# A change to a kernel

A Trainium2 kernel in raw Bass. Each change is traced through the code before it is run; then its result is given, and at the end why.

## The inputs

From the reference program:

~~~python
D_MODEL = 1024
BATCH = 1
SEQ = 1024
DEPTH = 1
DEC_BATCH = 8
DEC_SEQ = 4
PAST_LEN = 1024
PAGE_SIZE = 128
A_HEAD_DIM = 64
A_WIDTH = D_MODEL // 2
A_HEADS = A_WIDTH // A_HEAD_DIM
A_GROUPS = 2
A_HPG = A_HEADS // A_GROUPS
A_STATE = 64
A_CONV = 4
A_CONV_DIM = A_WIDTH + 2 * A_GROUPS * A_STATE
A_CHUNK = 128
B_CH = 16
B_WIDTH = D_MODEL // 2
B_GROUPS = B_WIDTH // B_CH
B_STATE = 64
C_HEAD_DIM = 64
C_WIDTH = D_MODEL // 2
C_HEADS = C_WIDTH // C_HEAD_DIM
C_KV_HEADS = 2
C_GQA = C_HEADS // C_KV_HEADS
C_KV_WIDTH = C_KV_HEADS * C_HEAD_DIM
WINDOW = 128
REL_BUCKETS = 32
REL_MAX_DIST = 128
D_FF = -(-8 * D_MODEL // (3 * 256)) * 256
N_BRANCH = 3
EPS = 1e-6
OFF_Z = 0
OFF_XBC = OFF_Z + A_WIDTH
OFF_DT = OFF_XBC + A_CONV_DIM
OFF_U = OFF_DT + A_HEADS
OFF_Q = OFF_U + B_WIDTH
OFF_K = OFF_Q + C_WIDTH
OFF_V = OFF_K + C_KV_WIDTH
OFF_GATE = OFF_V + C_KV_WIDTH
IN_COLS = OFF_GATE + N_BRANCH * D_MODEL
kernel_name = 'hybrid_ssd_s5_swa_step'
~~~

The reference program's inputs, by name, type and shape:

~~~text
x_prompt: float32 [1, 1024, 1024]
x_sample: float32 [8, 4, 1024]
state_ssd: float32 [1, 8, 8, 64, 64]
state_conv: float32 [1, 8, 3, 768]
state_s5_re: float32 [1, 8, 32, 64]
state_s5_im: float32 [1, 8, 32, 64]
cache_k: float32 [1, 8, 128, 2, 64]
cache_v: float32 [1, 8, 128, 2, 64]
norm1_w: float32 [1, 1024]
w_in: float32 [1, 1024, 5640]
conv_w: float32 [1, 4, 768]
conv_b: float32 [1, 768]
ssd_a_log: float32 [1, 8]
ssd_dt_bias: float32 [1, 8]
ssd_d: float32 [1, 8]
ssd_norm_w: float32 [1, 512]
s5_lam_re: float32 [1, 32, 64]
s5_lam_im: float32 [1, 32, 64]
s5_log_dt: float32 [1, 32]
s5_b_re: float32 [1, 32, 64, 16]
s5_b_im: float32 [1, 32, 64, 16]
s5_c_re: float32 [1, 32, 16, 64]
s5_c_im: float32 [1, 32, 16, 64]
s5_d: float32 [1, 32, 16]
s5_w_glu: float32 [1, 512, 1024]
attn_sinks: float32 [1, 8]
w_br_a: float32 [1, 512, 1024]
w_br_b: float32 [1, 512, 1024]
w_br_c: float32 [1, 512, 1024]
w_out: float32 [1, 1024, 1024]
norm2_w: float32 [1, 1024]
w_ffn_up: float32 [1, 1024, 5632]
w_ffn_down: float32 [1, 2816, 1024]
rel_bias: float32 [32, 8]
final_norm_w: float32 [1024]
~~~

## The kernel

This version passes the check below. Parts that the changes do not touch are left out, as marked.

~~~python
from contextlib import ExitStack
import math
import numpy as np
import concourse.bass as bass
from concourse import mybir
F32 = mybir.dt.float32
F32R = mybir.dt.float32r
BF16 = mybir.dt.bfloat16
ACT = mybir.ActivationFunctionType
ALU = mybir.AluOpType
AX = mybir.AxisListType
P = 128
D = 1024
SEQ = 1024
NSEQ, DSEQ = 8, 4
SMP = NSEQ * DSEQ
T = SEQ + SMP
KD = D // P
NBLK = SEQ // P
SUB = 8
CH = SEQ // SUB
CB = P // SUB
# ... lines 23 to 26 left out
CHUNKS = [(0, 384), (384, 384), (768, T - 768)]
NEG = -1e30
NBUCKET = 32
# ... lines 30 to 34 left out
UNIT0, TILE0, TILE_END = {}, {}, []
_u = _m = 0
for _name, _n, _per in STAGES:
    UNIT0[_name], TILE0[_name] = _u, _m
    for _ in range(_n):
        _m += _per
        _u += 1
        TILE_END.append(_m)
# ... lines 43 to 51 stand in the diff
    nf = np.maximum(n, 1).astype(np.float32)
    large = exact + (np.log(nf / np.float32(exact)) / np.float32(math.log(128 / exact))
                     * np.float32(NBUCKET - exact)).astype(np.int32)
    return np.where(n < exact, n, np.minimum(large, NBUCKET - 1))
PCOL = {}
def _fields():
    at = 0
# ... lines 59 to 66 left out
NPAR = _fields()
def shape_constants():
# ... lines 69 to 76 left out
    c["ones"] = np.ones((P, P))
    c["mask"] = np.where(c["tri"] > 0, 0.0, NEG)
    tri_s = ((bs[:, None] == bs[None, :]) & (ts[:, None] <= ts[None, :])).astype(np.float64)
# ... lines 80 to 94 stand in the diff
    hot[NBUCKET] = np.where(ok, 0.0, NEG)
    return c, hot
def build(nc, io):
    NG = 32
    NP = NG // 2
    UC = CH + 1 + 2 * NSEQ
    YC = CH + 1 + NSEQ
    top = ExitStack()
    ps_all = top.enter_context(nc.psum_tensor("ps", [P, 8, 512], F32))
    acc = [ps_all[:, n, :] for n in range(3)]
    bank = [ps_all[:, n, :] for n in range(8)]
    def sb(stack, name, shape, dt=F32):
        return stack.enter_context(nc.sbuf_tensor(name, shape, dt))
    def sem(name):
        return top.enter_context(nc.semaphore(name))
    HH = sb(top, "HH", [P, KD, T], F32R)
    HL = sb(top, "HL", [P, KD, T], F32R)
    WRAW = sb(top, "WRAW", [P, 2, 1024])
    WH = sb(top, "WH", [P, 2, 1024], F32R)
    WL = sb(top, "WL", [P, 2, 1024], F32R)
    GT = sb(top, "GT", [P, T])
    PRM = sb(top, "PRM", [P, NPAR])
    IDB = sb(top, "IDB", [P, P], BF16)
    MASKB = sb(top, "MASKB", [P, P], BF16)
    MASKSB = sb(top, "MASKSB", [SMP, SMP], BF16)
    ZERO = sb(top, "ZERO", [P, 1])
    RC = sb(top, "RC", [P, NBLK + 1])
    def prm(name, a=0, n=None):
        at, width = PCOL[name]
        return PRM[:, at + a:at + (width if n is None else a + n)]
    IDENT = prm("ident")
    ps5 = ExitStack()
# ... lines 127 to 145 stand in the diff
    OFF_re = sb(p1, "OFF_re", [P, NP, P])
    OFF_im = sb(p1, "OFF_im", [P, NP, P])
    STT = sb(p1, "STT", [P, 2, NP, P])
    KT = sb(p1, "KT", [P, NG, SUB, 16])
    U = sb(p1, "U", [P, NG, UC])
# ... lines 151 to 161 left out
    p1 = ExitStack()
    KTS = sb(p1, "KTS", [P, SUB, NG, 16])
    p1.close()
    p1 = ExitStack()
# ... lines 166 to 171 left out
    PU = sb(p2, "PU", [P, 8, T])
    PX = sb(p2, "PX", [P, 12, T])
    pc = ExitStack()
    pdt = ExitStack()
    DTT = sb(pdt, "DTT", [P, 10, 9, 8])
# ... lines 177 to 189 left out
    L = sb(pd, "L", [P, 8, P])
# ... lines 191 to 213 left out
    MT = PX[:, 10, 0:2 * 384].rearrange("p (a c) -> p a c", a=2)
# ... lines 215 to 234 left out
    def dma_sem(name):
        return sem("dma_" + name)
# ... lines 237 to 239 left out
    bsscr = nc.dram_tensor("bias_s_scratch", (8, BW_S), F32, kind="Internal").ap()
    N_OUT_TOTAL = 11 + 3 * KD
    LF = L[0:SMP, :, :].rearrange("p a b -> p (a b)")
    LS = LF[:, 0:512].rearrange("p (i h q) -> p i h q", i=2, h=8)
# ... lines 244 to 250 left out
    def softplus_and_cumsum(dve, do, sync, tt, ts, stt):
# ... lines 252 to 281 left out
        do(stt(f(5), f(5), 2.0, f(1), ALU.mult, ALU.add))
        sync()
# ... lines 284 to 289 stand in the diff
    acc_done = [sem(f"acc_done{n}") for n in range(3)]
    acc_free = [sem(f"acc_free{n}") for n in range(3)]
    sq_done, sq_used = sem("square_done"), sem("square_added")
# ... lines 293 to 298 stand in the diff
    kt_zero, tap_mm, tap_ev, s_kt = sem("kt_zeroed"), sem("taps_done"), sem("taps_evicted"), dma_sem("kt_shifted")
    stt_mm, stt_ev = sem("stt_transposed"), sem("stt_evicted")
# ... lines 301 to 319 left out
    s_bias = [dma_sem(f"bias_loaded{i}") for i in range(2)]
# ... lines 321 to 323 left out
    tp_mm, pt_ok, pv_mm, yc_ok = sem("probs_transposed"), sem("pt_ready"), sem("pv_done"), sem("y_c_ready")
    s_ks, ks_ok, s_vc, vn_mm, vn_ok = (dma_sem("k_cache"), sem("k_all_ready"), dma_sem("v_cache"),
# ... lines 326 to 332 stand in the diff
    rc_ok, rs_all = sem("rstd_by_token"), sem("rstd_spread")
    chain, row_tile = sem("dve_chain"), sem("row_tile_done")
    cn_sq, cn_add, cn_sum = sem("late_square_done"), sem("late_square_added"), sem("chunk_sum_done")
    cn_root, cn_rc, cn_rs = sem("chunk_root_done"), sem("chunk_rstd"), sem("chunk_rstd_spread")
# ... lines 337 to 343 stand in the diff
    def as_steps(a, n0, nb):
        return a[:, 0:SEQ].rearrange("p (s n c) -> p n s c", s=SUB, c=CB)[:, n0:n0 + nb]
    def as_blocks(a, nb):
# ... lines 347 to 354 stand in the diff
        def wait(eng, k):
            for n in range(3):
# ... lines 357 to 364 stand in the diff
             weight="norm2", stage="out"),
# ... lines 366 to 372 stand in the diff
        m = NORMS[q]
        for k in range(m["tiles"]):
            g = SQ_BASE[q] + k
            m["source_ready"](nc.scalar, k)
            if k >= 2:
                nc.scalar.wait_ge(sq_used, g - 1)
            nc.scalar.activation(m["sq"][k % 2][:], m["src"](k), ACT.Square).then_inc(sq_done, 1)
            if beside is not None:
# ... lines 381 to 392 stand in the diff
        g = SQ_BASE[q] + k
        dve.wait_ge(sq_done, g + 1)
        if k == 0:
            dve.tensor_copy(m["acc"][:], m["sq"][0][:]).then_inc(sq_used, 1)
        else:
            dve.wait_ge(sq_used, g)
            dve.tensor_tensor(m["acc"][:], m["acc"][:], m["sq"][k % 2][:], ALU.add).then_inc(sq_used, 1)
    def norm_sum_dve(q, first=0):
# ... lines 401 to 409 stand in the diff
        return bank[7 - n % 2][:, 496 + 4 * n:500 + 4 * n]
    def chunk_spread_at(n):
        return bank[6 + n % 2]
    def chunk_squares_act(q, n):
        m = NORMS[q]
        c0, w = CHUNKS[n]
        t0 = TILE0[m["stage"]]
        for k in LATE:
            nc.scalar.wait_ge(acc_free[n], t0 + k + 1)
# ... lines 419 to 421 left out
    def chunk_root_act(q, n):
        nc.scalar.wait_ge(cn_sum, 3 * (q - 2) + n + 1)
        parts = [(P, 3 * n, 3 * n + 3)] if n < 2 else [(P, 6, 8), (SMP, 8, 9)]
        for rows, a, b in parts:
            nc.scalar.activation(RC[0:rows, a:b], chunk_sums_at(n)[0:rows, a - 3 * n:b - 3 * n], ACT.Sqrt,
                                 bias=prm("eps")[0:rows], scale=1.0 / D).then_inc(cn_root, 1)
    def chunk_add_dve(q, n):
        m, dve = NORMS[q], nc.vector
        c0, w = CHUNKS[n]
# ... lines 431 to 442 left out
            dve.tensor_tensor(m["acc"][:, c0:c0 + w], m["acc"][:, c0:c0 + w], m["sq"][k % 2][:, c0:c0 + w],
                              ALU.add).then_inc(cn_add, 1)
    def chunk_recip_dve(q, n):
        dve = nc.vector
        dve.wait_ge(cn_root, 4 * (q - 2) + (n + 1 if n < 2 else 4))
        parts = [(P, 3 * n, 3 * n + 3)] if n < 2 else [(P, 6, 8), (SMP, 8, 9)]
        for rows, a, b in parts:
# ... lines 450 to 454 left out
            last = nc.tensor.matmul(chunk_sums_at(n)[0:w, j - 3 * n:j - 3 * n + 1], NORMS[q]["acc"][:, P * j:P * j + w],
                                    prm("ones", 0, 1), start=True, stop=True)
        last.then_inc(cn_sum, 1)
    def chunk_spread_pe(q, n):
# ... lines 459 to 465 left out
        last.then_inc(cn_rs, 1)
    def norm_sum_pe(q):
        m = NORMS[q]
        nc.tensor.wait_ge(sq_used, SQ_BASE[q] + m["tiles"])
        for j in range(NBLK + 1):
            w = P if j < NBLK else SMP
# ... lines 472 to 478 stand in the diff
                                    IDENT[0:w, 0:w], start=True, stop=True)
            if j % 3 == 2:
                last.then_inc(rs_all, 1)
    def pool_low(q, i):
        return q == 2 and i % 3 == 1
    def low_wait(eng, q, i):
        by_pool = sum(pool_low(q, x) for x in range(i + 1))
        eng.wait_ge(h_lo, HF_BASE[q] + i + 1 - by_pool)
        if by_pool:
            eng.wait_ge(h_lo_pool, by_pool)
    def norm_low_dve(q, i):
# ... lines 490 to 493 left out
        c0, w = CHUNKS[n]
        dve.wait_ge(h_hi, b + i + 1)
        dve.tensor_tensor(HL[:, k, c0:c0 + w], m["hf"][i % len(m["hf"])][:, 0:w], HH[:, k, c0:c0 + w].bitcast(F32),
                          ALU.subtract).then_inc(h_lo, 1)
    def norm_split_dve(q, i0=0, i1=3 * KD):
        m, dve = NORMS[q], nc.vector
        slots = len(m["hf"])
# ... lines 501 to 512 stand in the diff
                                     root, ALU.mult, ALU.mult).then_inc(hf_done, 1)
            if i >= 1:
                norm_low_dve(q, i - 1)
        if i1 == 3 * KD:
            norm_low_dve(q, i1 - 1)
    def norm_split_act(q, beside=None, i0=0, i1=3 * KD):
        m, b = NORMS[q], HF_BASE[q]
        for i in range(i0, i1):
            n, k = divmod(i, KD)
            c0, w = CHUNKS[n]
            nc.scalar.wait_ge(hf_done, b + i + 1)
            nc.scalar.copy(HH[:, k, c0:c0 + w], m["hf"][i % len(m["hf"])][:, 0:w]).then_inc(h_hi, 1)
            if beside is not None:
                beside(i)
    def y_dst(j):
        return PX[:, j, :] if j < 4 else PU[:, j - 4, :]
    ATTN_STEPS = [*range(NBLK), None, *range(NBLK, 2 * NBLK)]
    NSTEP = len(ATTN_STEPS)
# ... lines 531 to 558 stand in the diff
        sp.dma_start(WRAW[:, 0, :], io["w"][UNITS - 1]).then_inc(s_raw[0], 16)
        for n, (c0, w) in enumerate(CHUNKS):
            for k in range(0, KD, 2):
                sp.wait_ge(y_ok, KD * n + k + 1)
                sp.dma_start(io["y"][k][:, c0:c0 + w], X1[:, k, c0:c0 + w]).then_inc(s_out, 16)
        sp.wait_ge(s_out, 16 * N_OUT_TOTAL)
# ... lines 565 to 575 stand in the diff
                pool.wait_ge(acc_done[2], tiles_done)
            nc.gpsimd.tensor_tensor(WH[:, slot, :], WRAW[:, slot, :], bc(ZERO[:, 0:1], [P, 1024]),
                                    ALU.add).then_inc(w_hi, 1)
            pool.wait_ge(w_hi, lows_before + 1)
            nc.gpsimd.tensor_tensor(WL[:, slot, :], WRAW[:, slot, :], WH[:, slot, :].bitcast(F32),
                                    ALU.subtract).then_inc(split_ok, 1)
        def norm_lows():
            for i in range(3 * KD):
                if pool_low(2, i):
                    n, k = divmod(i, KD)
                    c0, w = CHUNKS[n]
                    pool.wait_ge(h_hi, HF_BASE[2] + i + 1)
                    nc.gpsimd.tensor_tensor(HL[:, k, c0:c0 + w], HF5[i % 6][:, 0:w], HH[:, k, c0:c0 + w].bitcast(F32),
                                            ALU.subtract).then_inc(h_lo_pool, 1)
# ... lines 590 to 603 stand in the diff
                split_apart(u)
                u += 1
# ... lines 606 to 613 stand in the diff
            pairs = (e - u) // 2
# ... lines 615 to 624 left out
    def _(pe):
        def mm3(out, k, slot, rh, rl, start, stop, apart=None):
            if apart is None:
                wh, wl = WH[:, slot, k * P:(k + 1) * P], WL[:, slot, k * P:(k + 1) * P]
            else:
                wh, wl = (a[:, k * P:(k + 1) * P] for a in high_low(apart))
            nc.tensor.matmul(out, wh, rl, start=start, stop=False)
            nc.tensor.matmul(out, wl, rh, start=False, stop=False)
            return nc.tensor.matmul(out, wh, rh, start=False, stop=stop)
# ... lines 634 to 642 left out
        def tile(no, slot, koff, nk, RH, RL, kbase=0, before=None, chunks=range(3), before_no=None):
# ... lines 644 to 653 left out
        def unit(u, slot, tiles):
            pe.wait_ge(split_ok, u + 1)
            for args, kw in tiles:
                tile(args[0], slot, *args[1:], **kw)
        def gate(g, chunks=range(3)):
            u = (UNIT0["gates1"] + g) if g < 12 else (UNIT0["gates2"] + g - 12)
            no = (TILE0["gates1"] + g) if g < 12 else (TILE0["gates2"] + g - 12)
            unit(u, u % 2, [((no, 0, KD, HH, HL), dict(chunks=chunks))])
# ... lines 662 to 666 left out
        def first_unit(name, before, pairs=4, nk=KD, RH=HH, RL=HL):
# ... lines 668 to 683 left out
        def first_pair(name, before):
            u, no = UNIT0[name], TILE0[name]
            pe.wait_ge(split_ok, u + 2)
            for n, (c0, w) in enumerate(CHUNKS):
                if no > 0:
                    pe.wait_ge(acc_free[n], no)
                for k in range(KD):
                    before(n, k)
                    for s in range(2):
                        last = mm3(acc_of(no + s, n)[:, 0:w], k, (u + s) % 2, HH[:, k, c0:c0 + w], HL[:, k, c0:c0 + w],
                                   k == 0, k == KD - 1, apart=u + s)
                        if k == KD - 1:
                            last.then_inc(acc_done[n], 1)
                    if (n, k) == (0, 4):
# ... lines 698 to 724 stand in the diff
            wt = (W_re, W_im)[i // 4]
# ... lines 726 to 732 stand in the diff
        pe.wait_ge(tap_ev, 1)
        for pr in range(NP):
# ... lines 735 to 891 left out
        def scores(p):
# ... lines 893 to 909 left out
            for i in range(4):
                at = (i % 2) * 256
# ... lines 912 to 918 left out
        gate(21, [1, 2])
# ... lines 920 to 926 stand in the diff
        for n in range(NBLK):
            nc.tensor.transpose(bank[6 + n // 4][:, (n % 4) * P:(n % 4 + 1) * P], blk(PX[:, 7, :], n), IDENT)
# ... lines 929 to 960 left out
        def pv(p):
# ... lines 962 to 965 left out
            if a is None:
                pe.wait_ge(s_vc, 16)
                for b in range(NSEQ):
                    for kv in range(2):
                        at = (2 * (b // 4) + kv) * P + 32 * (b % 4)
# ... lines 971 to 1013 left out
    def _(act):
# ... lines 1015 to 1020 left out
        def evict(no, dst):
            for n, (c0, w) in enumerate(CHUNKS):
                act.wait_ge(acc_done[n], no + 1)
                nc.scalar.copy(dst[:, c0:c0 + w], acc[n][:, 0:w]).then_inc(acc_free[n], 1)
        def evicted(no):
            for n in range(3):
                act.wait_ge(acc_free[n], no + 1)
        def gate(g):
            no = (TILE0["gates1"] + g) if g < 12 else (TILE0["gates2"] + g - 12)
            if g >= 1:
# ... lines 1031 to 1039 stand in the diff
        nc.scalar.activation(SF("mag"), SF("ar"), ACT.Exp).then_inc(mag_ok, 1)
# ... lines 1041 to 1079 stand in the diff
                           bank[5 + i % 2][:]).then_inc(stt_ev, 1)
        act.wait_ge(tap_mm, 1)
        act.wait_ge(kt_zero, 1)
        nc.scalar.copy(KTS[:, SUB - 1, :, :].rearrange("p g h -> p (g h)"), bank[7][:]).then_inc(tap_ev, 1)
# ... lines 1084 to 1090 stand in the diff
                pr = 4 * b + j
                act.wait_ge(y_ev, pr + 1)
# ... lines 1093 to 1129 left out
        for i, dst in enumerate(dests):
# ... lines 1131 to 1149 left out
        for n in range(NBLK + 1):
            smp = n == NBLK
            rows = SMP if smp else P
# ... lines 1153 to 1170 left out
            for h in range(8):
                dst = LS[:, 0, h, :] if smp else L[:, h, :]
                last = nc.scalar.activation(dst, bank[5 + h // 4][0:rows, (h % 4) * rows:(h % 4 + 1) * rows], ACT.Exp,
                                            bias=DTT[0:rows, 7, n, h:h + 1])
# ... lines 1175 to 1182 left out
        act.wait_ge(h_ok, NBLK + 1 + NSEQ)
# ... lines 1184 to 1188 left out
        outs_landed()
        act.wait_ge(yn_ok, 4)
# ... lines 1191 to 1198 stand in the diff
        def exps(p):
            act.wait_ge(sm_ok, p + 1)
# ... lines 1201 to 1214 left out
        def y_high(q):
            for j in range(4):
                src = [PU[:, j, :], PX[:, j, :], PU[:, 4 + j, :]][q]
# ... lines 1218 to 1285 left out
        for n, (c0, w) in enumerate(CHUNKS):
# ... lines 1287 to 1289 left out
        norm_squares_act(2, beside=lambda k: x_again(6 + k) if k < 2 else None)
# ... lines 1291 to 1294 left out
        norm_split_act(2, i1=3)
        chunk_squares_act(2, 2)
        norm_split_act(2, i0=3, i1=8)
        chunk_root_act(2, 2)
        norm_split_act(2, i0=8)
# ... lines 1300 to 1321 left out
        for n, (c0, w) in enumerate(CHUNKS):
# ... lines 1323 to 1327 left out
    def _(dve):
# ... lines 1329 to 1373 left out
        ts(SF("r"), SF("r"), PI, ALU.min, -PI, ALU.max).then_inc(red_pre, 1)
# ... lines 1375 to 1382 stand in the diff
        do(nc.vector.memset(PWA[:, 0, :, 0], 1.0))
        def unit(re, im):
            do(tt(t4[0], re, re))
            do(tt(t4[1], im, im))
            sync()
            do(tt(t4[0], t4[0], t4[1], ALU.add))
            sync()
            do(ts(t4[0], t4[0], -0.5, ALU.mult, 1.5, ALU.add))
            sync()
            do(tt(re, re, t4[0]))
            do(tt(im, im, t4[0]))
            sync()
# ... lines 1395 to 1422 left out
        do(tt(SF("f_re"), t4[0], SF("den")))
# ... lines 1424 to 1430 stand in the diff
        do(ts(BC[:, 3, :, :], BC[:, 3, :, :], -1.0, ALU.mult))
# ... lines 1432 to 1444 left out
        def combine(dst, a, x, b, y, op):
# ... lines 1446 to 1448 left out
            do(tt(v4(dst[:]), v4(dst[:]), tmp, op))
            sync()
# ... lines 1451 to 1459 stand in the diff
        sq(SF("q_re"), SF("q_im"), SF("cos"), SF("sin"))
        sq(SF("q2_re"), SF("q2_im"), SF("q_re"), SF("q_im"))
        sq(SF("up_re0"), SF("up_im0"), SF("q2_re"), SF("q2_im"))
        for lv in range(6):
            sq(SF(f"up_re{lv + 1}"), SF(f"up_im{lv + 1}"), SF(f"up_re{lv}"), SF(f"up_im{lv}"))
# ... lines 1465 to 1470 stand in the diff
        s3 = [P, NP, NSEQ]
# ... lines 1472 to 1667 left out
        for half in range(2):
            if half == 1:
                dve.wait_ge(ss_mm, NBLK + 4)
            else:
                dve.wait_ge(bt_ok, NBLK + 1)
            tt(BTM, bc(BT[0:SMP, :].unsqueeze(1), [SMP, 4, P]),
               bc(prm("seqmask", 4 * half, 4)[0:SMP, :].unsqueeze(2), [SMP, 4, P])).then_inc(btm_ok, 1)
            for b in range(4 * half, 4 * half + 4):
# ... lines 1676 to 1678 left out
                dve.wait_ge(ss_mm, NBLK + b + 1)
# ... lines 1680 to 1686 stand in the diff
        def maxima(p):
# ... lines 1688 to 1790 left out
        for n, (c0, w) in enumerate(CHUNKS):
# ... lines 1792 to 1905 left out
        at, n = PCOL[name]
# ... lines 1907 to 1941 left out
    ks = a["cache_k"][0].reshape(NSEQ, P, P).transpose(2, 0, 1)
# ... lines 1943 to 1949 left out
    io, arrays = {}, {}
    for name, v in ins.items():
        arrays["in_" + name] = _np.ascontiguousarray(v, dtype=f32)
        io[name] = nc.dram_tensor("in_" + name, v.shape, F32, kind="ExternalInput").ap()
    for name, shape in outs.items():
        io[name] = nc.dram_tensor("out_" + name, shape, F32, kind="ExternalOutput").ap()
# ... lines 1956 to 1974 left out
~~~

## The check

Each version is built for the chip and then run in the instruction-level simulator with its race detector on. The run must end, and the outputs must be finite and agree with the reference within bounds. A version can fail by a data race, a semaphore race, a deadlock, NaN or inf, wrong values, a read of memory that it has not written, or a refusal by the build. The simulator fills memory that was never written with NaN and refuses most reads of bytes that still belong to an earlier tile.

## Change 1, to the kernel above

~~~diff
--- before.py
+++ after.py
@@ -43,9 +43,9 @@
 UNITS = _u
 BW_P = CB * (2 * SUB - 1) * 2 * CB
 BW_S = DSEQ * (P + DSEQ)
-BW = BW_P + BW_S
-BHALF = BW // 2
-BSTEP = BHALF // 9
+BROUND = BW_P // 4
+BHALF = 264
+BW = 2 * BHALF
 def buckets(dist):
     n = np.maximum(dist, 0)
     exact = NBUCKET // 2
@@ -80,15 +80,8 @@
     c["tri_s"], c["negtri_s"], c["mask_s"] = tri_s, -tri_s, np.where(tri_s > 0, 0.0, NEG)
     c["seqmask"] = (bs[:, None] == np.arange(NSEQ)[None, :]).astype(np.float64)
     c["eps"] = np.full((P, 1), EPS)
-    cq = np.arange(CB)[:, None, None]
-    dl = np.arange(2 * SUB - 1)[None, :, None]
-    half, ck = np.arange(2)[None, :, None, None], np.arange(CB)[None, None, None, :]
-    cq, dl = cq[..., None], dl[:, None, :, :].transpose(0, 1, 2, 3)
-    dist_p = (SUB * (cq - ck) + P * (1 - half) + (SUB - 1) - dl).reshape(-1)
-    t = np.arange(DSEQ)[:, None]
-    k = np.arange(P + DSEQ)[None, :]
-    dist_s = (P + t - k).reshape(-1)
-    dist = np.concatenate([dist_p, dist_s])
+    col = np.arange(BHALF)
+    dist = np.concatenate([2 * P - 1 - col, P - 1 - col])
     ok = (dist >= 0) & (dist < P)
     hot = np.zeros((NBUCKET + 1, BW), np.float32)
     hot[buckets(dist), np.arange(BW)] = ok
@@ -127,19 +120,22 @@
     SP_ = sb(ps5, "SP", [P, 40, NG // 2])
     p0 = ExitStack()
     X0 = sb(p0, "X0", [P, KD, T])
-    SQ = sb(p0, "SQ", [P, 2, T])
-    ACC = sb(p0, "ACC", [P, T])
-    RS = sb(p0, "RS", [P, T])
+    UF = sb(p0, "UF", [P, 4, T])
     HF0 = sb(p0, "HF", [P, 2, 384])
     HF = [HF0[:, n, :] for n in range(2)]
     HOT = sb(p0, "HOT", [P, BHALF])
-    BTAB = sb(p0, "BTAB", [P, BHALF])
     RTAB = sb(p0, "RTAB", [P, 8])
+    BT8 = sb(p0, "BT8", [P, BHALF])
+    sb(p0, "padSQ", [P, 360])
+    SQ = sb(p0, "SQ", [P, 4, 384])
+    ACC = sb(p0, "ACC", [P, T])
+    WXH = sb(p0, "WXH", [P, 2, 1024], F32R)
+    WXL = sb(p0, "WXL", [P, 2, 1024], F32R)
     p0.close()
-    p1 = ExitStack()
-    sb(p1, "padUF", [P, 4 * NP * P])
-    UF = sb(p1, "UF", [P, 4, T])
-    p1.close()
+    p0 = ExitStack()
+    sb(p0, "padBTAB", [P, 5 * NP * P // 2])
+    BTAB = sb(p0, "BTAB", [P, BROUND + BW_S])
+    p0.close()
     p1 = ExitStack()
     W_re = sb(p1, "W_re", [P, NP, P])
     W_im = sb(p1, "W_im", [P, NP, P])
@@ -284,6 +280,9 @@
         dve.wait_ge(ea_ok, 1)
         tt(f(6), f(5), bc(DTT[:, 9, 0, :].unsqueeze(1), [P, 9, 8]), ALU.mult).then_inc(ap_ok, 1)
     s_par, s_x = dma_sem("params"), [dma_sem(f"x{k}") for k in range(KD)]
+    s_xc = [dma_sem("x_chunk1_first"), dma_sem("x_chunk1_last"), dma_sem("x_chunk2")]
+    pq_done, pq_used, pn_sum = sem("x_square_done"), sem("x_square_added"), sem("x_sum_done")
+    pn_root, pn_rc, pn_rs = sem("x_root_done"), sem("x_rstd"), sem("x_rstd_spread")
     s_hot = dma_sem("bucket_selection")
     s_raw = [dma_sem(f"weights{i}") for i in range(2)]
     consts_ok, split_ok = sem("consts_ok"), sem("weights_split")
@@ -293,6 +292,7 @@
     ns_done, rs_sq, rs_ok = sem("norm_sum_done"), sem("root_done"), sem("rstd_ready")
     hf_done, h_hi, h_lo = sem("h_full"), sem("h_high"), sem("h_low")
     bias_mm, bias_ev, s_bst = sem("bias_product"), sem("bias_evicted"), dma_sem("bias_stored")
+    bias_sp = sem("bias_spread")
     s_ust, s_uld, s_bc = dma_sem("u_stored"), dma_sem("u_loaded"), dma_sem("s5_params")
     u_zero, step_ok, ar_ok, mag_ok = sem("u_zeroed"), sem("s5_step"), sem("s5_ar"), sem("s5_mag")
     red_ok, sin_ok, w_ok, off_ok = sem("s5_angles"), sem("s5_sines"), sem("s5_W"), sem("s5_OFF")
@@ -326,7 +326,7 @@
                                        sem("v_new_transposed"), sem("v_new_ready"))
     yh_hi, yh_lo = sem("y_high"), sem("y_low")
     s_gt = [dma_sem(f"gate_loaded{i}") for i in range(2)]
-    mix_ok, mx_hi, mx_lo, s_x1 = sem("mix_added"), sem("mix_high"), sem("mix_low"), dma_sem("x_again")
+    mix_ok, mx_hi, mx_lo = sem("mix_added"), sem("mix_high"), sem("mix_low")
     f_hi, f_lo = sem("ffn_high"), sem("ffn_low")
     y_ok = sem("y_final")
     h_lo_pool = sem("h_low_by_pool")
@@ -337,7 +337,7 @@
     cn_used = sem("chunk_rstd_used")
     uscr = nc.dram_tensor("u_scratch", (512, T), F32, kind="Internal").ap()
     gscr = nc.dram_tensor("gelu_scratch", (512, T), F32, kind="Internal").ap()
-    bscr = nc.dram_tensor("bias_scratch", (8, BW), F32, kind="Internal").ap()
+    bscr = nc.dram_tensor("bias_scratch", (8, 2, BW_P // 2), F32, kind="Internal").ap()
     tscr = nc.dram_tensor("gate_scratch", (24, P, T), F32, kind="Internal").ap()
     def blk(a, n):
         return a[:, P * n:P * n + P]
@@ -347,8 +347,6 @@
         return a[:, 0:nb * P].rearrange("p (n s c) -> p n s c", s=SUB, c=CB)
     def bc(a, shape):
         return a.broadcast_to(shape)
-    def x_wait(eng, k):
-        eng.wait_ge(s_x[k], 16)
     def ssd_wait(eng, k):
         eng.wait_ge(ya_ok, NBLK + 1)
     def x1_wait(stage):
@@ -357,8 +355,7 @@
                 eng.wait_ge(acc_free[n], TILE0[stage] + k + 1)
         return wait
     NORMS = [
-        dict(tiles=KD, width=D, src=lambda k: X0[:, k, :], source_ready=x_wait, sq=[SQ[:, 0, :], SQ[:, 1, :]], acc=ACC, root=RS, hf=HF,
-             weight="norm1"),
+        dict(src=lambda k: X0[:, k, :], hf=HF, weight="norm1"),
         dict(tiles=4, width=512, src=lambda k: PX[:, k, :], source_ready=ssd_wait, sq=[ZQ, ZR], acc=ZA, root=ZR,
              hf=None, weight="ssd_norm"),
         dict(tiles=6, width=D, src=lambda k: X1[:, k, :], source_ready=x1_wait("out"), sq=[SQ5, GT], acc=AC5, hf=HF5,
@@ -366,7 +363,7 @@
         dict(tiles=6, width=D, src=lambda k: X1[:, k, :], source_ready=x1_wait("down3"), sq=[SQ5, GT], acc=AC5, hf=None,
              weight="normf", stage="down3"),
     ]
-    SQ_BASE = [0, 8, 12, 18]
+    SQ_BASE = [None, 0, 4, 10]
     LATE = (6, 7)
     HF_BASE = {0: 0, 2: 24}
     def norm_squares_act(q, beside=None):
@@ -381,12 +378,12 @@
                 beside(k)
     def norm_roots_act(q):
         m = NORMS[q]
-        nc.scalar.wait_ge(ns_done, q + 1)
+        nc.scalar.wait_ge(ns_done, 1)
         for rows, c0, c1 in ((P, 0, NBLK), (SMP, NBLK, NBLK + 1)):
             nc.scalar.activation(RC[0:rows, c0:c1], bank[3][0:rows, c0:c1], ACT.Sqrt, bias=prm("eps")[0:rows],
                                  scale=1.0 / m["width"]).then_inc(rs_sq, 1)
         for n, (c0, w) in enumerate(CHUNKS):
-            nc.scalar.wait_ge(rs_all, 3 * q + n + 1)
+            nc.scalar.wait_ge(rs_all, n + 1)
             nc.scalar.copy(m["root"][:, c0:c0 + w], bank[3 + n][:, 0:w]).then_inc(rs_ok, 1)
     def norm_add_dve(q, k):
         m, dve = NORMS[q], nc.vector
@@ -401,9 +398,92 @@
         m, dve = NORMS[q], nc.vector
         for k in range(first, m["tiles"]):
             norm_add_dve(q, k)
-        dve.wait_ge(rs_sq, 2 * q + 2)
+        dve.wait_ge(rs_sq, 2)
         for rows, c0, c1 in ((P, 0, NBLK), (SMP, NBLK, NBLK + 1)):
             dve.reciprocal(RC[0:rows, c0:c1], RC[0:rows, c0:c1]).then_inc(rc_ok, 1)
+    def u_bank(j, n):
+        return bank[j if n != 1 else (4, 7, 6, 5)[j]]
+    def x_square_at(n, k):
+        return (bank[5 + k % 2], bank[3 + 4 * (k % 2)], SQ[:, k % 4, :])[n][:, 0:CHUNKS[n][1]]
+    def x_sums_at(n):
+        return x_spread_at(n)[:, 496:500]
+    def x_spread_at(n):
+        return bank[(4, 7, 5)[n]]
+    def x_full(i):
+        return bank[5 + i % 2] if i < KD else HF[i % 2]
+    def x_loaded(n, k):
+        return s_x[k] if n == 0 else s_xc[k // 4] if n == 1 else s_xc[2]
+    def x_squares_act(n, ks):
+        c0, w = CHUNKS[n]
+        for k in ks:
+            nc.scalar.wait_ge(x_loaded(n, k), (16, 64, 128)[n])
+            ring = 2 if n < 2 else 4
+            if k >= ring:
+                nc.scalar.wait_ge(pq_used, KD * n + k - ring + 1)
+            nc.scalar.activation(x_square_at(n, k), X0[:, k, c0:c0 + w], ACT.Square).then_inc(pq_done, 1)
+    def x_add_dve(n, ks):
+        dve = nc.vector
+        c0, w = CHUNKS[n]
+        for k in ks:
+            i = KD * n + k
+            dve.wait_ge(pq_done, i + 1)
+            if k == 0:
+                dve.tensor_copy(ACC[:, c0:c0 + w], x_square_at(n, k)).then_inc(pq_used, 1)
+            else:
+                dve.wait_ge(pq_used, i)
+                dve.tensor_tensor(ACC[:, c0:c0 + w], ACC[:, c0:c0 + w], x_square_at(n, k), ALU.add).then_inc(pq_used, 1)
+    def x_sums_pe(n):
+        nc.tensor.wait_ge(pq_used, KD * n + KD)
+        for j in chunk_blocks(n):
+            w = P if j < NBLK else SMP
+            last = nc.tensor.matmul(x_sums_at(n)[0:w, j - 3 * n:j - 3 * n + 1], ACC[:, P * j:P * j + w],
+                                    prm("ones", 0, 1), start=True, stop=True)
+        last.then_inc(pn_sum, 1)
+    def x_root_act(n):
+        nc.scalar.wait_ge(pn_sum, n + 1)
+        parts = [(P, 3 * n, 3 * n + 3)] if n < 2 else [(P, 6, 8), (SMP, 8, 9)]
+        for rows, a, b in parts:
+            nc.scalar.activation(RC[0:rows, a:b], x_sums_at(n)[0:rows, a - 3 * n:b - 3 * n], ACT.Sqrt,
+                                 bias=prm("eps")[0:rows], scale=1.0 / D).then_inc(pn_root, 1)
+    def x_recip_dve(n):
+        dve = nc.vector
+        dve.wait_ge(pn_root, (1, 2, 4)[n])
+        parts = [(P, 3 * n, 3 * n + 3)] if n < 2 else [(P, 6, 8), (SMP, 8, 9)]
+        for rows, a, b in parts:
+            dve.reciprocal(RC[0:rows, a:b], RC[0:rows, a:b]).then_inc(pn_rc, 1)
+    def x_spread_pe(n):
+        nc.tensor.wait_ge(pn_rc, (1, 2, 4)[n])
+        for j in chunk_blocks(n):
+            w = P if j < NBLK else SMP
+            last = nc.tensor.matmul(x_spread_at(n)[:, P * (j % 3):P * (j % 3) + w], bc(RC[0:w, j:j + 1], [w, P]),
+                                    IDENT[0:w, 0:w], start=True, stop=True)
+        last.then_inc(pn_rs, 1)
+    def x_low_dve(i):
+        n, k = divmod(i, KD)
+        c0, w = CHUNKS[n]
+        nc.vector.wait_ge(h_hi, i + 1)
+        nc.vector.tensor_tensor(HL[:, k, c0:c0 + w], x_full(i)[:, 0:w], HH[:, k, c0:c0 + w].bitcast(F32),
+                                ALU.subtract).then_inc(h_lo, 1)
+    def x_split_dve(i0, i1):
+        dve = nc.vector
+        for i in range(i0, i1):
+            n, k = divmod(i, KD)
+            c0, w = CHUNKS[n]
+            dve.wait_ge(pn_rs, n + 1)
+            if i >= 2:
+                dve.wait_ge(h_lo, i - 1)
+            dve.scalar_tensor_tensor(x_full(i)[:, 0:w], X0[:, k, c0:c0 + w], prm("norm1", k, 1), x_spread_at(n)[:, 0:w],
+                                     ALU.mult, ALU.mult).then_inc(hf_done, 1)
+            if k >= 1:
+                x_low_dve(i - 1)
+            if k == KD - 1:
+                x_low_dve(i)
+    def x_split_act(i0, i1):
+        for i in range(i0, i1):
+            n, k = divmod(i, KD)
+            c0, w = CHUNKS[n]
+            nc.scalar.wait_ge(hf_done, i + 1)
+            nc.scalar.copy(HH[:, k, c0:c0 + w], x_full(i)[:, 0:w]).then_inc(h_hi, 1)
     def chunk_blocks(n):
         return range(3 * n, 3 * n + 3)
     def chunk_sums_at(n):
@@ -472,7 +552,7 @@
             last = nc.tensor.matmul(bank[3][0:w, j:j + 1], m["acc"][:, P * j:P * j + w], prm("ones", 0, 1), start=True,
                                     stop=True)
         last.then_inc(ns_done, 1)
-        nc.tensor.wait_ge(rc_ok, 2 * q + 2)
+        nc.tensor.wait_ge(rc_ok, 2)
         for j in range(NBLK + 1):
             w = P if j < NBLK else SMP
             last = nc.tensor.matmul(bank[3 + j // 3][:, P * (j % 3):P * (j % 3) + w], bc(RC[0:w, j:j + 1], [w, P]),
@@ -501,12 +581,8 @@
         for i in range(i0, i1):
             n, k = divmod(i, KD)
             c0, w = CHUNKS[n]
-            if q == 2:
-                dve.wait_ge(cn_rs, n + 1)
-                root = chunk_spread_at(n)[:, 0:w]
-            else:
-                dve.wait_ge(rs_ok, 3 * q + n + 1)
-                root = m["root"][:, c0:c0 + w]
+            dve.wait_ge(cn_rs, n + 1)
+            root = chunk_spread_at(n)[:, 0:w]
             if i >= slots:
                 low_wait(dve, q, i - slots)
             dve.scalar_tensor_tensor(m["hf"][i % slots][:, 0:w], m["src"](k)[:, c0:c0 + w], prm(m["weight"], k, 1),
@@ -531,28 +607,50 @@
     def branch_at(p):
         return p - 1 if p >= 1 else None
     def acc_of(no, n):
+        if no == TILE0["gates1"]:
+            return bank[4 + n]
         return bank[3 + n] if no in (TILE0["up0"] + 1, TILE0["out"] + 7, TILE0["down3"] + 7) else acc[n]
     def high_low(u):
         if u in (UNIT0["up0"], UNIT0["up0"] + 1):
             f = 4 + u - UNIT0["up0"]
             return FH[:, f, 0:1024], FL[:, f, 0:1024]
+        if u in (2, 3):
+            return WXH[:, u - 2, :], WXL[:, u - 2, :]
         return WH[:, u % 2, :], WL[:, u % 2, :]
     block = top.enter_context(nc.Block())
     @block.sync
     def _(sp):
-        sp.dma_start(PRM[:], io["params"]).then_inc(s_par, 16)
-        for k in range(KD):
-            sp.dma_start(X0[:, k, :], io["x"][k]).then_inc(s_x[k], 16)
-        for u in range(2):
-            sp.dma_start(WRAW[:, u, :], io["w"][u]).then_inc(s_raw[u], 16)
+        def first_weights(u):
+            if u >= 2:
+                sp.wait_ge(split_ok, u - 1)
+            sp.dma_start(WRAW[:, u % 2, :], io["w"][u]).then_inc(s_raw[u % 2], 16)
+        def x_chunk(n):
+            c0, w = CHUNKS[n]
+            for k in range(KD):
+                sp.dma_start(X0[:, k, c0:c0 + w], io["x"][k][:, c0:c0 + w]).then_inc(x_loaded(n, k), 16)
+        first_weights(0)
+        x_chunk(0)
+        first_weights(1)
         sp.dma_start(HOT[:], io["hot"]).then_inc(s_hot, 16)
         sp.dma_start(RTAB[:], io["rtab"]).then_inc(s_hot, 16)
+        x_chunk(1)
+        first_weights(2)
+        x_chunk(2)
+        first_weights(3)
         sp.dma_start(BC[:], io["bc"]).then_inc(s_bc, 16)
         sp.dma_start(S0[:], io["s0"]).then_inc(s_bc, 16)
+        for u in (4, 5, 6):
+            first_weights(u)
+        sp.wait_ge(s_ust, 64)
+        sp.wait_ge(u_zero, 1)
+        for st in range(SUB):
+            sp.dma_start(U[st * 16:(st + 1) * 16, :, 0:CH],
+                         bass.AP(tensor=uscr.tensor, offset=st * CH, ap=[[T, 16], [16 * T, NG], [1, CH]])).then_inc(s_uld, 16)
+        first_weights(7)
         def weights(i, u, slot):
             sp.wait_ge(split_ok, u - 1)
             sp.dma_start(WRAW[:, slot, :], io["w"][bass.ds(u, 1)].rearrange("a p n -> (a p) n")).then_inc(s_raw[slot], 16)
-        with sp.Fori(1, UNITS // 2) as i:
+        with sp.Fori(4, UNITS // 2) as i:
             for slot in range(2):
                 weights(i, i * 2 + slot, slot)
         sp.wait_ge(split_ok, UNITS - 2)
@@ -565,11 +663,7 @@
     @block.gpsimd
     def _(pool):
         nc.gpsimd.memset(ZERO[:], 0.0).then_inc(consts_ok, 1)
-        pool.wait_ge(s_par, 16)
-        nc.gpsimd.tensor_copy(IDB[:], IDENT).then_inc(consts_ok, 1)
-        nc.gpsimd.tensor_copy(MASKB[:], prm("mask")).then_inc(consts_ok, 1)
-        nc.gpsimd.tensor_copy(MASKSB[:], prm("mask_s")[0:SMP, :]).then_inc(consts_ok, 1)
-        pool.wait_ge(consts_ok, 4)
+        pool.wait_ge(consts_ok, 1)
         def split(slot, loaded, lows_before, tiles_done):
             pool.wait_ge(s_raw[slot], loaded)
             if tiles_done is not None:
@@ -590,14 +684,15 @@
         def split_apart(u):
             wh, wl = high_low(u)
             pool.wait_ge(s_raw[u % 2], 16 * (u // 2 + 1))
-            pool.wait_ge(mx_lo, 3 * KD)
+            if u >= UNIT0["up0"]:
+                pool.wait_ge(mx_lo, 3 * KD)
             nc.gpsimd.tensor_tensor(wh, WRAW[:, u % 2, :], bc(ZERO[:, 0:1], [P, 1024]), ALU.add).then_inc(w_hi, 1)
             pool.wait_ge(w_hi, u + 1)
             nc.gpsimd.tensor_tensor(wl, WRAW[:, u % 2, :], wh.bitcast(F32), ALU.subtract).then_inc(split_ok, 1)
         u = 0
         while u < UNITS:
             need = [None if v < 2 else TILE_END[v - 2] for v in range(UNITS)]
-            apart = (UNIT0["up0"], UNIT0["up0"] + 1)
+            apart = (2, 3, UNIT0["up0"], UNIT0["up0"] + 1)
             for v in apart:
                 need[v + 2] = need[v]
             if u in apart:
@@ -606,8 +701,15 @@
                 if u == UNIT0["up0"] + 2:
                     norm_lows()
                 continue
+            if u == 6:
+                pool.wait_ge(acc_done[2], 4)
+                nc.gpsimd.memset(U[:, :, CH:UC], 0.0).then_inc(u_zero, 1)
+                pool.wait_ge(s_par, 16)
+                nc.gpsimd.tensor_copy(IDB[:], IDENT).then_inc(consts_ok, 1)
+                nc.gpsimd.tensor_copy(MASKB[:], prm("mask")).then_inc(consts_ok, 1)
+                nc.gpsimd.tensor_copy(MASKSB[:], prm("mask_s")[0:SMP, :]).then_inc(consts_ok, 1)
             e = u + 1
-            if u >= 2 and u + 1 < UNITS:
+            if u >= 6 and u + 1 < UNITS:
                 d = need[u + 1] - need[u]
                 while e < UNITS and e not in apart and need[e] - need[e - 1] == d:
                     e += 1
@@ -698,27 +800,59 @@
                         chunk_sums_pe(2, 2)
                     if (n, k) == (1, 1):
                         chunk_spread_pe(2, 2)
+        def bias_by_distance(half):
+            r = 64 * half
+            if half == 0:
+                pe.wait_ge(s_hot, 32)
+            nc.tensor.matmul(bank[2][r:r + 8, 0:BHALF], RTAB[r:r + NBUCKET + 1, :], HOT[r:r + NBUCKET + 1, :], start=True,
+                             stop=True).then_inc(bias_mm, 1)
+        def u_pair_first_chunk(j, beside):
+            pe.wait_ge(split_ok, j + 2)
+            c0, w = CHUNKS[0]
+            for k in range(KD):
+                pe.wait_ge(h_lo, k + 1)
+                for s in range(2):
+                    last = mm3(u_bank(j + s, 0)[:, 0:w], k, (j + s) % 2, HH[:, k, c0:c0 + w], HL[:, k, c0:c0 + w],
+                               k == 0, k == KD - 1, apart=j + s)
+                    if k == KD - 1:
+                        last.then_inc(acc_done[0], 1)
+                if k in beside:
+                    beside[k]()
+        def u_chunk(j, n):
+            c0, w = CHUNKS[n]
+            if n == 2:
+                pe.wait_ge(acc_free[0], j + 1)
+            if (n, j) == (1, 3):
+                pe.wait_ge(hf_done, 3 * KD)
+            for k in range(KD):
+                if j == 0:
+                    pe.wait_ge(h_lo, KD * n + k + 1)
+                last = mm3(u_bank(j, n)[:, 0:w], k, j % 2, HH[:, k, c0:c0 + w], HL[:, k, c0:c0 + w], k == 0, k == KD - 1,
+                           apart=j)
+            last.then_inc(acc_done[n], 1)
         pe.wait_ge(s_par, 16)
-        norm_sum_pe(0)
-        pe.wait_ge(s_hot, 32)
-        for i in range(18):
-            half, q = divmod(i, 9)
-            if i >= 2:
-                pe.wait_ge(bias_ev, i - 1)
-            r = 64 * half
-            nc.tensor.matmul(bank[6 + i % 2][r:r + 8, 0:BSTEP], RTAB[r:r + NBUCKET + 1, :],
-                             HOT[r:r + NBUCKET + 1, q * BSTEP:(q + 1) * BSTEP], start=True, stop=True).then_inc(bias_mm, 1)
+        x_sums_pe(0)
+        x_spread_pe(0)
+        u_pair_first_chunk(0, {2: lambda: bias_by_distance(0), 4: lambda: bias_by_distance(1), 6: lambda: x_sums_pe(1)})
+        pe.wait_ge(bias_ev, 2)
+        u_pair_first_chunk(2, {0: lambda: x_spread_pe(1), 5: lambda: x_sums_pe(2)})
         for j in range(4):
-            unit(j, j % 2, [((j, 0, KD, HH, HL),
-                             dict(before=(lambda n, k: pe.wait_ge(h_lo, 8 * n + k + 1)) if j == 0 else None))])
+            u_chunk(j, 1)
+            if j == 0:
+                x_spread_pe(2)
+        for j in range(4):
+            u_chunk(j, 2)
+        pe.wait_ge(acc_free[1], 4)
+        gate(0)
         pe.wait_ge(w_ok, 1)
-        pe.wait_ge(bias_ev, 18)
         for pr in range(NP):
             for part, wt in ((0, W_re), (1, W_im)):
                 last = nc.tensor.matmul(bank[7][:, pr * 32:(pr + 1) * 32], wt[:, pr, :],
                                         CDG[:, part, pr, :, :].rearrange("p e h -> p (e h)"),
                                         start=(part == 0), stop=(part == 1))
         last.then_inc(tap_mm, 1)
+        for n in range(3):
+            pe.wait_ge(acc_free[n], TILE0["gates1"] + 1)
         for i in range(8):
             if i >= 2:
                 pe.wait_ge(stt_ev, i - 1)
@@ -726,7 +860,6 @@
             for j in range(4):
                 last = nc.tensor.transpose(bank[5 + i % 2][:, j * P:(j + 1) * P], wt[:, 4 * (i % 4) + j, :], IDENT)
             last.then_inc(stt_mm, 1)
-        gate(0)
         gate(1)
         pe.wait_ge(stt_ev, 8)
         pe.wait_ge(s_uld, 16 * 16)
@@ -920,7 +1053,7 @@
         pe.wait_ge(h_ok, NBLK + 1 + NSEQ)
         norm_sum_pe(1)
         gate(22)
-        pe.wait_ge(rs_ok, 6)
+        pe.wait_ge(rs_ok, 3)
         scores(0)
         gate(23)
         pe.wait_ge(ye_ok, NBLK + 1)
@@ -1031,9 +1164,12 @@
                 act.wait_ge(s_gst, 16 * g)
             for n, (c0, w) in enumerate(CHUNKS):
                 act.wait_ge(acc_done[n], no + 1)
-                nc.scalar.activation(GT[:, c0:c0 + w], acc[n][:, 0:w], ACT.Tanh, scale=0.5).then_inc(acc_free[n], 1)
+                nc.scalar.activation(GT[:, c0:c0 + w], acc_of(no, n)[:, 0:w], ACT.Tanh, scale=0.5).then_inc(acc_free[n], 1)
+                if g == 0 and n == 1:
+                    load_u()
             evicted(no)
             act.dma_start(tscr[g], GT[:]).then_inc(s_gst, 16)
+        act.dma_start(PRM[:], io["params"]).then_inc(s_par, 16)
         act.wait_ge(s_par, 16)
         nc.scalar.activation(SF("step"), prm("log_dt"), ACT.Exp).then_inc(step_ok, 1)
         act.wait_ge(ar_ok, 1)
@@ -1041,39 +1177,78 @@
         act.wait_ge(red_ok, 1)
         nc.scalar.activation(SF("sin"), SF("r"), ACT.Sin)
         nc.scalar.activation(SF("cos"), SF("r2"), ACT.Sin).then_inc(sin_ok, 1)
-        norm_squares_act(0)
-        norm_roots_act(0)
-        def bias_row(i):
-            if i < 18:
-                half, q = divmod(i, 9)
-                r = 64 * half
-                act.wait_ge(bias_mm, i + 1)
-                nc.scalar.copy(BTAB[r:r + 8, q * BSTEP:(q + 1) * BSTEP], bank[6 + i % 2][r:r + 8, 0:BSTEP]).then_inc(bias_ev, 1)
-        norm_split_act(0, beside=bias_row)
-        act.wait_ge(h_lo, 24)
-        act.wait_ge(bias_ev, 18)
-        act.dma_start(bscr[:, 0:BHALF], BTAB[0:8, :]).then_inc(s_bst, 16)
-        act.dma_start(bscr[:, BHALF:BW_P], BTAB[64:72, 0:BW_P - BHALF]).then_inc(s_bst, 16)
-        act.dma_start(bsscr, BTAB[64:72, BW_P - BHALF:BHALF]).then_inc(s_bst, 16)
+        def bias_rows(half):
+            r = 64 * half
+            act.wait_ge(bias_mm, half + 1)
+            nc.scalar.copy(BT8[r:r + 8, :], bank[2][r:r + 8, 0:BHALF]).then_inc(bias_ev, 1)
+        def bias_spread(rnd):
+            if rnd == 0:
+                act.wait_ge(bias_ev, 2)
+                act.wait_ge(hf_done, 3 * KD)
+            else:
+                act.wait_ge(s_bst, 48)
+            for q in range(CB // 2):
+                cq = CB // 2 * rnd + q
+                for half in range(2):
+                    r = 64 * half
+                    dst = BTAB[r:r + 8, q * (2 * SUB - 1) * CB:(q + 1) * (2 * SUB - 1) * CB]
+                    at = 120 - SUB * cq
+                    for dl0, n in ((0, SUB), (SUB, SUB - 1)):
+                        src = BT8[r:r + 8, at + dl0:at + dl0 + SUB * CB].rearrange("h (c d) -> h d c", d=SUB)[:, 0:n, :]
+                        last = nc.scalar.copy(dst.rearrange("h (d c) -> h d c", c=CB)[:, dl0:dl0 + n, :], src)
+            if rnd == 0:
+                for t in range(DSEQ):
+                    last = nc.scalar.copy(BTAB[0:8, BROUND + t * (P + DSEQ):BROUND + (t + 1) * (P + DSEQ)],
+                                          BT8[0:8, P - 1 - t:2 * P - 1 - t + DSEQ])
+            last.then_inc(bias_sp, 1)
+            act.wait_ge(bias_sp, rnd + 1)
+            for half in range(2):
+                act.dma_start(bscr[:, half, rnd * BROUND:(rnd + 1) * BROUND],
+                              BTAB[64 * half:64 * half + 8, 0:BROUND]).then_inc(s_bst, 16)
+            if rnd == 0:
+                act.dma_start(bsscr, BTAB[0:8, BROUND:BROUND + BW_S]).then_inc(s_bst, 16)
+        def evict_u(j, n):
+            c0, w = CHUNKS[n]
+            nb = min(w // P, NBLK - c0 // P)
+            act.wait_ge(acc_done[n], j + 1)
+            last = nc.scalar.copy(as_steps(UF[:, j, :], c0 // P, nb), as_blocks(u_bank(j, n), nb))
+            if w > nb * P:
+                last = nc.scalar.copy(UF[:, j, SEQ:T], u_bank(j, n)[:, nb * P:w])
+            last.then_inc(acc_free[n], 1)
+        def load_u():
+            act.wait_ge(s_ust, 64)
+            act.wait_ge(u_zero, 1)
+            for t in range(DSEQ):
+                src = bass.AP(tensor=uscr.tensor, offset=SEQ + t * NSEQ, ap=[[T, 16], [16 * T, NG], [1, NSEQ]])
+                act.dma_start(U[t * 16:(t + 1) * 16, :, CH + 1:YC], src).then_inc(s_uld, 16)
+                act.dma_start(U[(t + 4) * 16:(t + 5) * 16, :, YC:UC], src).then_inc(s_uld, 16)
+        x_squares_act(0, range(KD))
+        x_squares_act(1, range(4))
+        x_root_act(0)
+        x_split_act(0, 4)
+        x_squares_act(1, range(4, KD))
+        bias_rows(0)
+        x_split_act(4, 6)
+        bias_rows(1)
+        x_split_act(6, 8)
+        x_root_act(1)
+        x_squares_act(2, range(4))
+        x_split_act(8, 12)
+        x_squares_act(2, range(4, KD))
+        x_split_act(12, 16)
+        x_root_act(2)
+        x_split_act(16, 24)
         for j in range(4):
-            for n, (c0, w) in enumerate(CHUNKS):
-                nb = min(w // P, NBLK - c0 // P)
-                act.wait_ge(acc_done[n], j + 1)
-                last = nc.scalar.copy(as_steps(UF[:, j, :], c0 // P, nb), as_blocks(acc[n], nb))
-                if w > nb * P:
-                    last = nc.scalar.copy(UF[:, j, SEQ:T], acc[n][:, nb * P:w])
-                last.then_inc(acc_free[n], 1)
-            evicted(TILE0["u"] + j)
+            evict_u(j, 0)
+        bias_spread(0)
+        for j in range(4):
+            evict_u(j, 1)
+        bias_spread(1)
+        for j in range(4):
+            evict_u(j, 2)
+            act.wait_ge(acc_free[2], j + 1)
             act.dma_start(uscr[j * P:(j + 1) * P, :], UF[:, j, :]).then_inc(s_ust, 16)
-        act.wait_ge(s_ust, 64)
-        act.wait_ge(u_zero, 1)
-        for s in range(SUB):
-            act.dma_start(U[s * 16:(s + 1) * 16, :, 0:CH],
-                          bass.AP(tensor=uscr.tensor, offset=s * CH, ap=[[T, 16], [16 * T, NG], [1, CH]])).then_inc(s_uld, 16)
-        for t in range(DSEQ):
-            src = bass.AP(tensor=uscr.tensor, offset=SEQ + t * NSEQ, ap=[[T, 16], [16 * T, NG], [1, NSEQ]])
-            act.dma_start(U[t * 16:(t + 1) * 16, :, CH + 1:YC], src).then_inc(s_uld, 16)
-            act.dma_start(U[(t + 4) * 16:(t + 5) * 16, :, YC:UC], src).then_inc(s_uld, 16)
+        gate(0)
         for i in range(8):
             act.wait_ge(stt_mm, i + 1)
             nc.scalar.copy(STT[:, i // 4, 4 * (i % 4):4 * (i % 4) + 4, :].rearrange("p a b -> p (a b)"),
@@ -1084,7 +1259,7 @@
         act.wait_ge(tap_ev, 1)
         for t in range(SUB - 1):
             act.dma_start(KTS[0:(t + 1) * 16, t, :, :], KTS[(SUB - 1 - t) * 16:P, SUB - 1, :, :]).then_inc(s_kt, 16)
-        for g in range(4):
+        for g in range(1, 4):
             gate(g)
         for b in range(4):
             for j in range(4):
@@ -1191,8 +1366,8 @@
         def load_bias(half):
             for s in range(SUB):
                 act.dma_start(BIAS[s * CB:(s + 1) * CB, :, half * P:half * P + P],
-                              bass.AP(tensor=bscr.tensor, offset=(SUB - 1 - s + half * (2 * SUB - 1)) * CB,
-                                      ap=[[(2 * SUB - 1) * 2 * CB, CB], [BW, 8], [1, P]])).then_inc(s_bias[half], 16)
+                              bass.AP(tensor=bscr.tensor, offset=half * (BW_P // 2) + (SUB - 1 - s) * CB,
+                                      ap=[[(2 * SUB - 1) * CB, CB], [BW_P, 8], [1, P]])).then_inc(s_bias[half], 16)
         load_bias(1)
         gate(22)
         load_bias(0)
@@ -1375,8 +1550,18 @@
         dve.wait_ge(red_pre, 1)
         sync()
         dve.sem_inc(red_ok, 1)
-        norm_sum_dve(0)
-        norm_split_dve(0)
+        x_add_dve(0, range(KD))
+        x_add_dve(1, range(4))
+        x_recip_dve(0)
+        x_split_dve(0, 4)
+        x_add_dve(1, range(4, KD))
+        x_split_dve(4, 8)
+        x_recip_dve(1)
+        x_split_dve(8, 12)
+        x_add_dve(2, range(KD))
+        x_split_dve(12, 16)
+        x_recip_dve(2)
+        x_split_dve(16, 24)
         dve.wait_ge(mag_ok, 1)
         dve.wait_ge(sin_ok, 1)
         t4 = [TS4[:, i, :, 0] for i in range(4)]
@@ -1424,7 +1609,6 @@
         do(tt(SF("f_im"), t4[2], SF("den")))
         sync()
         dve.wait_ge(s_bc, 32)
-        dve.wait_ge(bias_mm, 18)
         rt = [OFF_re[:, 2 * i:2 * i + 2, :].rearrange("p a b -> p (a b)").rearrange("p (a h) -> p a h", h=16) for i in range(4)]
         cmul(BC[:, 0, :, :], BC[:, 1, :, :], BC[:, 0, :, :], BC[:, 1, :, :],
              bc(SF("f_re").unsqueeze(2), [P, NP, 16]), bc(SF("f_im").unsqueeze(2), [P, NP, 16]), rt)
@@ -1451,9 +1635,7 @@
         combine(W_re, pdr, b_re, pdi, b_im, ALU.subtract)
         combine(W_im, pdr, b_im, pdi, b_re, ALU.add)
         dve.sem_inc(w_ok, 1)
-        dve.wait_ge(s_bst, 48)
         do(nc.vector.memset(HST[:], 0.0))
-        nc.vector.memset(U[:, :, CH:UC], 0.0).then_inc(u_zero, 1)
         def sq(o_re, o_im, re, im):
             cmul(o_re, o_im, re, im, re, im, t4)
             unit(o_re, o_im)
@@ -1465,6 +1647,7 @@
         for a, b in (("mag2", "mag"), ("mag4", "mag2"), ("mag8", "mag4")):
             do(tt(SF(a), SF(b), SF(b)))
             sync()
+        dve.wait_ge(s_bst, 80)
         combine(OFF_re, c_re, par, nc_im, pai, ALU.add)
         combine(OFF_im, nc_im, par, c_re, pai, ALU.subtract)
         dve.sem_inc(off_ok, 1)
@@ -1680,7 +1863,7 @@
                 tt(H0[:, b, :, :], H0[:, b, :, :], bank[(3, 4)[b % 2]][:, 0:256].rearrange("p (k d) -> p k d", d=HD),
                    ALU.add).then_inc(h_ok, 1)
         norm_sum_dve(1)
-        dve.wait_ge(rs_ok, 6)
+        dve.wait_ge(rs_ok, 3)
         for k in range(4):
             stt(PX[:, k, :], PX[:, k, :], prm("ssd_norm", k, 1), ZR[:], ALU.mult, ALU.mult).then_inc(yn_ok, 1)
         dve.wait_ge(s_bias[1], 8 * 16)
~~~

### Trace

1. Hunks in order.
 - Constants: BROUND=1920, BHALF=264, BW=528; the host `dist` becomes a distance line.
 - Buffers: p0 is laid out again (X0, UF, HF, HOT, RTAB, BT8, padSQ, SQ, ACC, WXH, WXL), and BTAB goes behind a pad.
 - Semaphores: s_xc, pq_*, pn_* and bias_sp come in; s_x1 goes. bscr is reshaped; SQ_BASE and the counts of norm 1 are rebased.
 - New x_* helpers normalise per chunk through banks 3 to 7. u_bank and acc_of change.
 - SP: chunked x loads, weights 0 to 7 by hand, half of the U loads. Pool: units 2 and 3 apart, U memset, constants copied late.
 - PE, ACT and DVE sequences are rebuilt; load_bias gets new strides; the s_bst wait moves.

2. Memory, in fp32 words from the p0/p1 base. X0 8·1056 = 0..8448; UF ..12672; HF ..13440; HOT ..13704; RTAB ..13712; BT8 ..13976; pad ..14336; SQ ..15872; ACC ..16928; WXH ..18976; WXL ..21024. In p1: W_re 0..2048, W_im ..4096, OFF_re ..6144, OFF_im ..8192, STT ..12288, KT ..16384, U 32·145 = ..21024. BTAB is 5120..7568. p0 used to end near 21650, so space shrinks.

3. Does BTAB hit live bytes? It lies in X0, and bias_spread(0) has `act.wait_ge(hf_done, 3 * KD)`, the last read of X0. DVE's `rt` covers OFF_re[:, 0:8], words 4096..5120, ending exactly at BTAB. W_re and W_im stop at 4096. OFF_re is filled only after `dve.wait_ge(s_bst, 80)`: five stores, 3 in round 0 and 2 in round 1. That same wait also ends the reads of BT8.

4. Bias values. For half and cq the source index is 120-8cq+dl+8ck, so the distance is 128(2-half)-1-index = 8(cq-ck)+128(1-half)+7-dl, the old formula. The largest end is 120+8+128=256, within 264. For the samples, index 127-t+k gives 128+t-k, ending at 259. load_bias at (7-s)·16 with row step 240 and head step 7680 reads [cq][dl][ck] inside one half of 3840. Correct. BTAB is reused in round 1 after `s_bst` 48, which is three full DMAs.

5. Chunk 0 start. Squares go to banks 5 and 6, with k=2 waiting pq_used≥1, so bank 5 has been read. Chunk 1 squares use banks 3 and 7; k=2 waits 9 and k=4 waits 11. Sums 0 go to bank 4 columns 496..498 after pq_used 8. Root, reciprocal (pn_root 1), then spread (pn_rc 1) into bank 4 follow in a chain, so ACT has left bank 4. x_full(0) writes bank 5 after pn_rs 1, which implies pq_used 8.

6. x_full in PSUM: DVE writes bank 6 for i=1 while ACT reads bank 5 for i=0. i=2 needs h_lo≥1, and low 0 needs h_hi≥1, so ACT is out of bank 5. At i=7 it is h_lo≥6, issued at i=6. Each DVE instruction has one PSUM input: X0 with the spread, or x_full with HH. Outputs there are fp32, which the Trainium skill's PSUM page allows.

7. Bias products in bank 2: half 0 at k=2 (h_lo 3), half 1 at k=4 (h_lo 5). Could ACT be reading rows 0:8 as PE writes rows 64:72? h_lo 5 needs h_hi 5, and ACT issues that copy after bias_rows(0); they are also different quadrants. No cycle: h_lo 3 comes from x_split(0,4), and ACT has done split 0..3 before bias_rows(0). For bias_rows(1), ACT has done 4 and 5, so low 4 is possible.

8. Pair 2 writes banks 2 and 3 after `bias_ev` 2 and after x_sums_pe(1) waited pq_used 16, so both are free. x_spread_pe(1) into bank 7 waits pn_rc 2; DVE reaches recip(1) after split 7, and ACT reaches root 1 after split 7. x_sums_pe(2) waits pq_used 24: DVE adds after split 8..11, and ACT's square k=4 needs pq_used 17, already past its split 8..11. The chain moves.

9. Chunk 1 of u. Bank 4 at j=0 needs h_lo 9, so spread 0 has been read. Bank 7 at j=1 comes after h_lo 16, the last read of spread 1. Spread 2 goes into bank 5 after pn_rc 4, when ACT has read its sums. Bank 6 at j=2 is free. Bank 5 at j=3 waits hf_done 24. Every reader is out.

10. Chunk 2 writes bank j after acc_free[0]≥j+1. ACT gets there after split 23, which needs only DVE. gate(0) uses banks 4, 5, 6 after acc_free[1] 4. The taps use bank 7, evicted by the same count. Transposes in 5 and 6 wait acc_free[n] ≥ 5, taking gates1 as tile 4. gate(1) returns to banks 0 to 2, whose chunk 2 evictions that wait covers.

11. Weights. need[4]=need[2]=1 and need[5]=need[3]=2: WH slots 0 and 1 are rewritten after tiles 0 and 1 end chunk 2. SP loads u=4 after split_ok 3, u=6 after 5, u=7 after 6, u=8 in Fori(4) after 7. w_hi≥u+1 fits split_apart. Pool at u=6 waits acc_done[2]≥4; PE needs only splits 0..3 for that, and split 5 (unit 4) for gate(0) is issued before it.

12. U lies over ACC, WXH and WXL. acc_done[2]=4 follows the last u matmul, so the memset is safe. SP and ACT both wait s_ust 64 and u_zero 1. They issue 8+8 DMAs, and PE waits the full 256. The skill's DMA page warns that a partial count can pass too early when several in flight share a semaphore; PE here waits for the full count. STT is written after gate(0), whose load_u waited s_ust 64, so UF has been read out.

13. DVE before s_bst 80: HST memset and the `tmp` of combine. Their places are in left-out lines. The padding that puts SQ at 14336, the second half of KT, suggests tmp sits over SQ and ACC, which are dead by then, but that is not printed.

14. Late constants: IDB, MASKB and MASKSB are copied before split 6 and bring consts_ok to 4. Any wait of their readers is left out; their users come much later, after many splits. Pool's early wait drops to 1, enough for ZERO.

15. Rebased counts: norm 1 now gives ns_done 1, rc_ok 2, rs_sq 2, rs_all 3, rs_ok 3. SQ_BASE 0, 4, 10 drops eight uniformly. h_lo still reaches 24 before HF_BASE[2]. s_x[k] stays at 16.

16. Weighing: no printed order fails. The riskiest access is BTAB and U over live p0 buffers; hf_done 24, s_bst 80 and acc_done[2] 4 close it. What remains open is the unseen tmp, HST and KTS places and the readers of the constants; a fault there would be a data race. The forecast is a pass.

Verdict before the run: it passes the check (chance of passing: 80 in 100).

### Result

The version passed the check. It also gave the right result on a Trainium2 chip.

## Why change 1 passed

A near version failed with a data race:

~~~text
PsumBankConflict: PSUM bank conflict (core 0): Activation READ(ps) and the earlier PE WRITE(ps) both use PSUM bank 4, partitions 0-31, and nothing orders them: the earlier instruction is PE instruction #127 and engine Activation is only synchronized with PE instructions through #101.
Prior Instruction I-584 :  PE Matmult out=[dt.float32@ps_set+2048:[[4096, 128], [1, 384]]] in=[dt.float32r@HH_set+4608:[[8448, 128], [1, 384]], dt.float32r@WL_set+512:[[2048, 128], [1, 128]]] start_tensor_calc=False stop_tensor_calc=False tile_size=(128, 128) tile_position=(0, 0) 
[cut]
~~~

From that version to this one:

~~~diff
--- before.py
+++ after.py
@@ -407,5 +407,5 @@
         return (bank[5 + k % 2], bank[3 + 4 * (k % 2)], SQ[:, k % 4, :])[n][:, 0:CHUNKS[n][1]]
     def x_sums_at(n):
-        return bank[4][:, 496 + 4 * n:500 + 4 * n]
+        return x_spread_at(n)[:, 496:500]
     def x_spread_at(n):
         return bank[(4, 7, 5)[n]]
~~~

The tightest place is where each chunk's sums of squares sit while ACT reads them. In this version `return x_spread_at(n)[:, 496:500]` puts the chunk 2 sums in bank 5. After `x_root_act(2)` has been fed, PE's next write there is `x_spread_pe(2)`. It waits for `pn_rc` 4, which DVE raises only after `pn_root` 4, so ACT has finished reading.

The near version kept all the sums in bank 4. PE then starts `u_chunk(0, 1)`, whose `u_bank(0, 1)` is bank 4, and waits only for `h_lo` 9 to 16. ACT issues `x_root_act(2)` after `x_split_act(12, 16)`, and none of these `h_lo` counts covers that read.

The message fits. `ps_set+2048` is bank 4, and `HH_set+4608` is 4·1056+384, so k=4 of chunk 1. Counting matmuls gives 3+3+48+2+3=59, then 3+36+3=101, the last sum of chunk 2. Then 12+12+2=127 is the `WL` product at k=4. The reading instruction is cut off; it is very likely the chunk 2 root, ordered through #101 by `pn_sum` 3.

The rule is in the message and on the PSUM page: two engines on one bank and quadrant need an order, whatever the columns.

The trace in hindsight. The forecast was right. Step 9 decided it: it orders PE's next write to bank 5 behind `pn_rc` 4, "when ACT has read its sums". Step 8 followed the counts of `x_sums_pe(2)` without naming its bank.

Step 10 is false: "after split 23, which needs only DVE". `x_split_dve(16, 24)` waits for `pn_rs` 3, which PE raises in `x_spread_pe(2)`. No cycle follows, because PE issues that before it waits for `acc_free[0]`.

Step 13 guessed where `tmp` lies, and step 14 left open the readers of the late constants; both rested on left-out lines. The pass settles both in the simulator, and the chip gave the right result. Step 16 ranked BTAB and U as riskiest and left out the bank of the sums.

To carry over. When a kernel is split into chunks that overlap and small results share a PSUM bank with larger outputs, find for each small read the next TensorE write to that whole bank, and the semaphore that puts this write after the read.
